# A change to a kernel

A Trainium2 kernel in raw Bass. Each change is traced through the code before it is run; then its result is given, and at the end why.

## The inputs

From the reference program:

~~~python
D_MODEL = 1024
BATCH = 1
SEQ = 512
DEPTH = 1
CHUNK = 64
EPS = 1e-6
D_MIX = D_MODEL
ATT_HEADS = 8
ATT_KV_HEADS = 2
ATT_HEAD_DIM = 64
ATT_REP = ATT_HEADS // ATT_KV_HEADS
WINDOW = 128
WIN_CHUNKS = WINDOW // CHUNK
ATT_WIDTH = ATT_HEADS * ATT_HEAD_DIM
KV_WIDTH = ATT_KV_HEADS * ATT_HEAD_DIM
SGU_WIDTH = D_MIX - ATT_WIDTH
SGU_GROUPS = 4
SGU_GROUP_DIM = SGU_WIDTH // SGU_GROUPS
SGU_LEN = 128
IN_WIDTH = ATT_WIDTH + 2 * KV_WIDTH + 2 * SGU_WIDTH
PEER_HEADS = 8
N_KEYS = 128
N_EXPERTS = N_KEYS * N_KEYS
PEER_TOPK = 16
D_KEY = 256
D_HALF = D_KEY // 2
PEER_TOKEN_BLOCK = 128
kernel_name = "hybrid_swa_sink_gmlp_peer_block"
_drawn_inputs = setup_inputs
def setup_inputs(seed: int = 0) -> dict:
    key = jax.random.key(seed)
    ks = jax.random.split(key, 20)
    D = D_MODEL
    nrm = lambda k, shape, s: jax.random.normal(k, shape, jnp.float32) * s
    gain = lambda k: 1.0 + nrm(k, (DEPTH, D), 0.05)
    return {
        "x": nrm(ks[0], (BATCH, SEQ, D), 1.0),
        "c": nrm(ks[1], (BATCH, D), 1.0),
        "w_ada": nrm(ks[2], (DEPTH, D, 6 * D), 0.5 * D ** -0.5),
        "b_ada": nrm(ks[3], (DEPTH, 6 * D), 0.01),
        "g_pre_mix": gain(ks[4]),
        "g_post_mix": gain(ks[5]),
        "g_pre_ffn": gain(ks[6]),
        "g_post_ffn": gain(ks[7]),
        "w_in": nrm(ks[8], (DEPTH, D, IN_WIDTH), D ** -0.5),
        "attn_sinks": nrm(ks[9], (DEPTH, ATT_HEADS), 1.0),
        "sgu_norm": 1.0 + nrm(ks[10], (DEPTH, SGU_WIDTH), 0.05),
        "sgu_w": nrm(ks[11], (DEPTH, SGU_GROUPS, SGU_LEN, SGU_LEN), SGU_LEN ** -0.5),
        "sgu_b": 1.0 + nrm(ks[12], (DEPTH, SGU_GROUPS, SGU_LEN), 0.1),
        "w_out": nrm(ks[13], (DEPTH, D_MIX, D), D_MIX ** -0.5),
        "peer_query": nrm(ks[14], (DEPTH, D, PEER_HEADS * D_KEY), D ** -0.5),
        "peer_keys": nrm(ks[15], (DEPTH, PEER_HEADS, 2, N_KEYS, D_HALF), D_HALF ** -0.5),
        "peer_down": nrm(ks[16], (DEPTH, N_EXPERTS, D), D ** -0.5),
        "peer_up": nrm(ks[17], (DEPTH, N_EXPERTS, D), D ** -0.5),
    }
def setup_inputs(seed=0):
    import zlib
    import numpy as np
    out = dict(_drawn_inputs(seed))
    spreads = {}
    factors = {'g_post_ffn': 4.136, 'attn_sinks': 4.288}
    for name, (base, spread) in spreads.items():
        noise = np.random.default_rng([zlib.crc32(name.encode()), seed]).standard_normal(out[name].shape)
        drawn = base * np.exp(spread * noise) if base else spread * noise
        out[name] = __import__('jax').numpy.asarray(drawn.astype(out[name].dtype))
    for name, factor in factors.items():
        out[name] = (out[name] * factor).astype(out[name].dtype)
    return out
~~~

## The kernel

This version passes the check below. Parts that the changes do not touch are left out, as marked.

~~~python
from contextlib import ExitStack
import concourse.bass as bass
from concourse import mybir
F32 = mybir.dt.float32
F32R = mybir.dt.float32r
U32 = mybir.dt.uint32
ALU = mybir.AluOpType
ACT = mybir.ActivationFunctionType
AXX = mybir.AxisListType.X
P = 128
D = 1024
T = 512
KT = D // P
# ... lines 14 to 18 left out
SGU = D - ATT
GROUPS = SGU // P
IN_W = ATT + 2 * KVW + 2 * SGU
K_AT, V_AT = ATT, ATT + KVW
U_AT, SV_AT = ATT + 2 * KVW, ATT + 2 * KVW + SGU
PH = 8
TOPK = 16
KEYS = 128
TILES = KEYS
EPS = 1e-6
LOWEST = -3.0e38
ADA_COLUMN_A = [2, 3, 0, 1]
ADA_ROW_1 = [4, 5]
ADA_COLUMN_B = [8, 9, 6, 7]
ADA_ROW_2 = [10, 11]
ADA_ORDER = ADA_COLUMN_A + ADA_ROW_1 + ADA_COLUMN_B + ADA_ROW_2
ADA_SLOTS, ADA_PIECES = 3, 4
SH1, SC1, SH2, SC2 = 0, 8, 24, 32
# ... lines 37 to 43 stand in the diff
HEAD_STEPS = 3 * 20 + 12
TB = 8
BY_ACT = 2
GB = NB - 1
TD = GB * P
PICKS = PH * TOPK
ROWS_16, ROWS_4 = 3, 8
AT_4 = ROWS_16 * TOPK
AT_1 = AT_4 + (ROWS_4 - ROWS_16) * 4
SUMS = AT_1 + TOPK - ROWS_4
OUTS = 2 * GB
IN_FRONT, PER_HEAD, AT_PICKS, BETWEEN = 4, 5, 10, 3
TURNS, AFTER = TD // (2 * TB), 4
PICKS_G = IN_FRONT + PER_HEAD * (PH - 1) + AT_PICKS
FIRST_G = PICKS_G + BETWEEN
AFTER_G = FIRST_G + TURNS
EARLY = AFTER_G + AFTER
# ... lines 61 to 63 left out
SLOTS = 3
# ... lines 65 to 67 left out
def rounds_plan():
    steps, late = [], 0
    for r in range(ROUNDS):
# ... lines 71 to 74 left out
        for half in range(2):
            if r:
                steps.append(("D", a + half))
            for _ in range((quota + 1 - half) // 2):
# ... lines 79 to 84 left out
UPS = [n for kind, n in PLAN if kind == "U"]
# ... lines 86 to 89 left out
AHEAD = 2
# ... lines 91 to 95 left out
DOTS_EARLY = DOTS_ROUTING + DOTS_TURNS
# ... lines 97 to 109 left out
def row_use(n):
    return sum(row_slot(m) == row_slot(n) for m in range(n + 1))
# ... lines 112 to 119 left out
    first = LAST_DOT + 2
# ... lines 121 to 125 left out
def ada_use(n):
    return sum(ada_slot(m) == ada_slot(n) for m in range(n + 1))
# ... lines 128 to 135 left out
    def wait(self, but=0):
# ... lines 137 to 151 left out
def build_block(nc, x, c, w_ada, b_ada, g_pre_mix, g_post_mix, g_pre_ffn, g_post_ffn, w_in, attn_sinks,
                sgu_norm, sgu_w, sgu_b, w_out, peer_query, peer_keys, peer_down, peer_up, down_t, keys_t, w_q, out):
    ctx = ExitStack()
    with ctx:
# ... lines 156 to 164 left out
        modc = kept("modc", [48])
        scale1 = kept("scale1", [KT])
# ... lines 167 to 173 left out
        hThi = Region(nc, x1_at, kept.at)("hThi", [KT, T], F32R)
# ... lines 175 to 195 left out
        hT = r("hT", [KT, T])
        hTlo = Region(nc, hT_at, r.at)("hTlo", [KT, T], F32R)
        w_in_at = r.at
        w_in_sb = r("w_in_sb", [KT, IN_W])
        w_lo = Region(nc, w_in_at, r.at)("w_lo", [KT, IN_W], F32R)
# ... lines 201 to 316 left out
        for k in range(2):
            r = Region(nc, stage_at + k * KEYS * CHUNK_T * 4, stage_at + (k + 1) * KEYS * CHUNK_T * 4)
            for g in range(2):
                gate[g].append(r(f"gate{g}_{k}", [CHUNKS, GSET, CHUNK_T]))
# ... lines 321 to 327 left out
        bank = [ctx.enter_context(nc.psum_tensor(f"bank{i}", [P, 512], F32)) for i in range(8)]
# ... lines 329 to 340 left out
        def w_part(i):
            if W_SV <= i < W_U:
                rows = slice(2 * (i - W_SV), 2 * (i - W_SV) + 2)
                return rows, slice(SV_AT, SV_AT + SGU), whi_sv[:, rows, :]
            rows = slice(0, KT)
            if i == W_K:
                return rows, slice(K_AT, K_AT + KVW), whi_k[:]
            if i == W_V:
                return rows, slice(V_AT, V_AT + KVW), whi_v[:]
            if i < W_V:
                return rows, slice((i - W_Q) * P, (i - W_Q + 1) * P), whi_q[i - W_Q][:]
            at = (i - W_U) * P
            return rows, slice(U_AT + at, U_AT + at + P), whi_u[:, :, at:at + P]
        def out_half(q, s):
            return slice(2 * q, 2 * q + 2), slice(s * 512, s * 512 + 512)
        def halves_of(b):
            return (1, 0) if b == NB - 1 else (0, 1)
        def mixed(b, s):
            return 2 * b + halves_of(b).index(s) + 1
# ... lines 360 to 368 left out
        ada_in = [[sem(f"ada_in{i}_{q}") for q in range(ADA_PIECES)] for i in range(ADA_SLOTS)]
# ... lines 370 to 375 left out
        gate_in = [[sem(f"gate_in{g}_{i}") for i in range(2)] for g in range(2)]
# ... lines 377 to 381 left out
        pe_rows, pe_wT, pe_ada, pe_h1, pe_z = (sem(n) for n in ("pe_rows", "pe_wT", "pe_ada", "pe_h1", "pe_z"))
# ... lines 383 to 388 left out
        act_hhi, act_w, dve_hlo, dve_w = (sem(n) for n in ("act_hhi", "act_w", "dve_hlo", "dve_w"))
        act_silu, act_ss, act_root, act_h1, act_z, act_sv = (
            sem(n) for n in ("act_silu", "act_ss", "act_root", "act_h1", "act_z", "act_sv"))
# ... lines 392 to 401 left out
        dve_ms, dve_rms1, dve_mod, dve_h1, dve_wT = (
            sem(n) for n in ("dve_ms", "dve_rms1", "dve_mod", "dve_h1", "dve_wT"))
# ... lines 404 to 417 left out
        def _(sp):
# ... lines 419 to 433 left out
            sp.dma_start(w_in_sb[:, :, ATT:U_AT], w_in_v[:, :, ATT:U_AT]).then_inc(w_kv_in, 16)
            sp.dma_start(w_in_sb[:, :, 0:ATT], w_q.rearrange("(k p) n -> p k n", p=P)).then_inc(w_q_in, 16)
# ... lines 436 to 441 left out
            sp.dma_start(w_in_sb[:, :, SV_AT:], w_in_v[:, :, SV_AT:]).then_inc(w_sv_in, 16)
            load_ada(5)
            load_ada(6)
            sp.dma_start(w_in_sb[:, :, U_AT:SV_AT], w_in_v[:, :, U_AT:SV_AT]).then_inc(w_u_in, 16)
# ... lines 446 to 534 left out
            for kind, n in PLAN:
# ... lines 536 to 541 left out
                elif u < TILES:
# ... lines 543 to 554 left out
            for n, b in enumerate((GB, 0, 1, 2)):
                for s in range(2):
                    half = slice(s * 512, s * 512 + 512)
# ... lines 558 to 561 left out
        def _(gp):
# ... lines 563 to 576 left out
            def split_wq(h, s):
                gp.wait_ge(act_wq, 2 * h + s + 1)
                gp.tensor_tensor(wqlo[s][:], wq[s][:], wqhi[s][:].bitcast(F32), ALU.subtract).then_inc(wq_lo, 1)
            def measure_hits(h):
# ... lines 581 to 585 left out
                for s in range(2):
                    gp.tensor_tensor(hit[s][:], pairf[h % 2][:, s].unsqueeze(3).broadcast_to([P, NB, TOPK, TOPK]),
                                     iota[:, 0:TOPK].unsqueeze(1).unsqueeze(1).broadcast_to([P, NB, TOPK, TOPK]),
                                     ALU.subtract).then_inc(pool_off, 1)
# ... lines 590 to 639 left out
        def _(act):
# ... lines 641 to 645 left out
            for b in range(NB):
                act.wait_ge(x_in[b], 16)
                act.activation(xn1[:, b, :], x1[:, b, :], ACT.Square, accum_out=ssq[:, b:b + 1]).then_inc(act_ss, 1)
            act.wait_ge(dve_ms, 1)
            act.activation(root[:, 0:NB], ssq[:, 0:NB], ACT.Sqrt).then_inc(act_root, 1)
            act.wait_ge(dve_rms1, 1)
            act.wait_ge(zeros_ok, 3)
            for b in range(NB):
                act.activation(xn1[:, b, :], x1[:, b, :], ACT.Identity, bias=kT[:, 0:1],
                               scale=root[:, b:b + 1]).then_inc(act_xn1, 1)
            def w_hi(i):
                rows_i, columns_i, hi = w_part(i)
                act.activation(hi, w_in_sb[:, rows_i, columns_i], ACT.Copy).then_inc(act_w, 1)
# ... lines 659 to 672 stand in the diff
                w_hi(i)
            act.wait_ge(pe_wT, 1)
            w_hi(W_V)
            def scores_out(b):
                if b >= 2:
                    act.wait_ge(pe_pt, 2 * b - 2)
                for s in range(2):
                    act.wait_ge(pe_s, 2 * b + s + 1)
                    act.activation(s_sb[b % 2][:, 4 * s:4 * s + 4, :].rearrange("p h k -> p (h k)"),
                                   bank[1 + s][:], ACT.Copy).then_inc(act_s, 1)
            def exps(b):
                act.wait_ge(dve_sub, 2 * b + 2)
                for k in range(HEADS):
                    act.activation(s_sb[b % 2][:, k, :], s_sb[b % 2][:, k, :], ACT.Exp, bias=amin[:, k:k + 1],
                                   accum_out=asum[:, k:k + 1]).then_inc(act_exp, 1)
                act.activation(asink[b % 2][:], asink[b % 2][:], ACT.Exp).then_inc(act_exp, 1)
            def transposed_out(b):
                if b >= 2:
                    act.wait_ge(pe_o, b - 1)
                for s in range(2):
                    act.wait_ge(pe_pt, 2 * b + s + 1)
                    act.activation(pT[b % 2][:, 4 * s:4 * s + 4, :].rearrange("p h k -> p (h k)"),
                                   bank[3 + s][:], ACT.Copy).then_inc(act_pt, 1)
            def attended_out(b):
                act.wait_ge(pe_o, b + 1)
# ... lines 698 to 703 stand in the diff
                    act.activation(kT[:, CHUNK:], got[:], ACT.Copy).then_inc(act_z, 1)
                elif m < Z_V:
                    act.activation(qT[:, m - Z_Q, :], got[:], ACT.Copy, scale=HD ** -0.5).then_inc(act_z, 1)
                elif m == Z_V:
                    act.activation(vT[:, CHUNK:], got[:], ACT.Copy).then_inc(act_z, 1)
                elif m == Z_VS:
                    act.activation(v[:].rearrange("p b n -> p (b n)"), got[:], ACT.Copy)
                    act.activation(vs[:].rearrange("p b n -> p (b n)"), bank[4][:], ACT.Copy).then_inc(act_z, 1)
                elif m < Z_U:
                    act.activation(sv[:, m - Z_SV, :], got[:], ACT.Gelu, accum_out=svsum[:, m - Z_SV:m - Z_SV + 1]).then_inc(act_z, 1)
                else:
                    act.activation(uT[:, m - Z_U, :], got[:], ACT.Gelu).then_inc(act_z, 1)
                if m == Z_Q + 1:
# ... lines 717 to 719 left out
                elif m == Z_V:
# ... lines 721 to 723 left out
                elif m == Z_SV:
                    scores_out(0)
                elif m == Z_SV + 1:
                    exps(0)
                    scores_out(1)
                elif m == Z_SV + 2:
                    transposed_out(0)
                    exps(1)
                elif m == Z_SV + 3:
                    attended_out(0)
                    scores_out(2)
                elif m == Z_U:
                    transposed_out(1)
                    exps(2)
                elif m == Z_U + 1:
                    attended_out(1)
                    scores_out(3)
                    for b in range(NB):
                        act.wait_ge(dve_center, b + 1)
                        if b:
                            act.wait_ge(act_sv, b)
                        act.activation(ajunk, sv[:, b, :], ACT.Square,
                                       accum_out=ssq[:, 4 + b:5 + b]).then_inc(act_sv, 1)
                elif m == Z_U + 2:
                    transposed_out(2)
# ... lines 749 to 764 stand in the diff
            out_hi(3, 1)
            act.wait_ge(act_o, NB)
            act.wait_ge(dve_sgu, GROUPS)
            heads_hi(0)
            heads_hi(1)
            for q in range(4):
                out_hi(q, 0)
            for b in range(2, NB):
                heads_hi(b)
            def weights_hi(h, halves, first=False):
                for s in halves:
                    act.wait_ge(wq_in[s], 16 * h + 16)
                    if not first:
                        act.wait_ge(pe_q, 2 * h - 1 + s)
                    act.activation(wqhi[s][:], wq[s][:], ACT.Copy).then_inc(act_wq, 1)
            def down_hi(n, s, first=False):
# ... lines 781 to 783 left out
                act.activation(dhi[s][:], down_tile(n)[:], ACT.Copy).then_inc(act_dhi, 1)
# ... lines 785 to 792 left out
            def queries_out(h, halves, first=False):
                for s in halves:
# ... lines 795 to 797 left out
                    act.activation(pqT[s][:], bank[1 + s][:], ACT.Copy).then_inc(act_q, 1)
            def scores_of_out(h, halves, first=False):
                for s in halves:
# ... lines 801 to 803 left out
                    act.activation(score[s][:].rearrange("p b k -> p (b k)"), bank[3 + s][:],
                                   ACT.Copy).then_inc(act_sc, 1)
            def hits_of(h, s):
# ... lines 807 to 810 left out
                act.activation(flat, flat, ACT.Relu, bias=ones[:, 0:1], scale=-1.0).then_inc(act_hit, 1)
# ... lines 812 to 827 left out
            def h2_hi(b):
                act.wait_ge(dve_htmp, KT * (b + 1))
                act.activation(h2hi[:, :, b * P:(b + 1) * P], htmp[b % 2][:], ACT.Copy).then_inc(act_h2, 1)
# ... lines 831 to 851 left out
            for s in range(2):
                act.wait_ge(pe_hn, s + 1)
                act.activation(h2nat[:, s * 512:s * 512 + 512], bank[3 + s][:], ACT.Copy).then_inc(act_hn, 1)
# ... lines 855 to 862 left out
            for h in range(1, PH):
# ... lines 864 to 873 left out
                if h == PH - 1:
                    act.wait_ge(dve_bsub, 1)
                    best_exp(slice(0, PH - 1))
# ... lines 877 to 885 left out
            best_exp(slice(PH - 1, PH))
# ... lines 887 to 891 left out
            for k in range(3):
                act.wait_ge(pe_pick, k + 1)
                act.activation(pickT[:, k, :], bank[4 + k][:, 0:TD], ACT.Copy).then_inc(act_pick, 1)
            act.wait_ge(act_pick, 3)
            act.wait_ge(dve_ids, PH)
            def hot_rows(m, u):
                for k in range(TB - BY_ACT, TB):
                    act.activation(onehot2[u][:, k, :], iota[:], ACT.Abs, bias=pickT[:, 1, m * TB + k:m * TB + k + 1],
                                   scale=-1.0).then_inc(act_away, 1)
                act.wait_ge(act_away, BY_ACT * (m + 1))
                own = onehot2[u][:, TB - BY_ACT:, :]
                act.activation(own, own, ACT.Relu, bias=ones[:, 0:1], scale=-1.0).then_inc(act_hot, 1)
            def gates_out(w, i, u):
                for s in range(2):
                    act.wait_ge(pe_g, 4 * (TURNS_C * w + i) + 2 * u + s + 1)
                    act.activation(
                        stage[w % 2][:, :, i * (2 * TB) + u * TB + 4 * s:i * (2 * TB) + u * TB + 4 * s + 4],
                        bank[1 + 2 * u + s][:].rearrange("p (t i) -> p i t", t=4),
                        ACT.Copy).then_inc(act_g, 1)
            def store_chunk(w, keys_1, signal):
                act.dma_start(gates_dram[w, :, keys_1, :], stage[w % 2][:, keys_1, :]).then_inc(signal, 16)
            def store_turns(w):
                act.wait_ge(act_g, (w + 1) * (CHUNK_T // 4))
                if w < CHUNKS - 1:
                    store_chunk(w, slice(0, KEYS), stored[w % 2])
                else:
                    store_chunk(w, slice(0, 16), stored_part[0])
                    store_chunk(w, slice(EARLY, EARLY + 16), stored_part[0])
                    store_chunk(w, slice(16, EARLY), stored_part[1])
                    store_chunk(w, slice(EARLY + 16, KEYS), stored_part[1])
# ... lines 922 to 937 left out
            def act_hi(u):
# ... lines 939 to 942 left out
                act.activation(ahi[j][:], gelu[j][:], ACT.Copy).then_inc(act_ahi, 1)
            def up_hi(u):
# ... lines 945 to 948 left out
                act.activation(uhi[j][:], up[j][:], ACT.Copy).then_inc(act_uhi, 1)
# ... lines 950 to 966 left out
            for k, (kind, n) in enumerate(PLAN):
# ... lines 968 to 971 left out
                elif u < TILES:
# ... lines 973 to 982 left out
            for b in range(GB):
                for s in range(2):
# ... lines 985 to 988 left out
                    if s == 0:
                        act.wait_ge(act_ss, NB + 3 * NB + 2 * b + 2)
                        act.activation(ssq[:, 24 + b:25 + b], ssq[:, 24 + b:25 + b], ACT.Identity, bias=eps[:],
                                       scale=1.0 / D).then_inc(act_half, 1)
                act.wait_ge(act_half, b + 1)
                act.wait_ge(act_ss, NB + 3 * NB + 2 * b + 3)
                act.activation(root[:, 16 + b:17 + b], ssq[:, 28 + b:29 + b], ACT.Sqrt, bias=ssq[:, 24 + b:25 + b],
                               scale=1.0 / D).then_inc(act_root, 1)
        @block.vector
        def _(ve):
            ch = Chain(ve, dve)
            def mean_square(dst, src, width):
                return ve.tensor_scalar(dst, src, 1.0 / width, EPS, ALU.mult, ALU.add)
# ... lines 1002 to 1004 left out
            def multiply_ada(n, between=None):
                if n >= 2:
                    ve.wait_ge(pe_ada, n - 1)
                a, dst = ada[ada_slot(n)], part[n % 2]
                for k in range(KT):
# ... lines 1010 to 1013 left out
                    if k < 2:
                        ch.mark(ve.tensor_scalar(dst[:, k, :], a[:, k, :], c_col[:, k:k + 1], None, ALU.mult))
# ... lines 1016 to 1018 left out
                    ch.mark(ve.scalar_tensor_tensor(out=dst[:, k % 2, :], in0=a[:, k, :], scalar=c_col[:, k:k + 1],
                                                    in1=dst[:, k % 2, :], op0=ALU.mult, op1=ALU.add))
                ch.wait()
                ve.tensor_tensor(dst[:, 0, :], dst[:, 0, :], dst[:, 1, :], ALU.add).then_inc(dve_ada, 1)
# ... lines 1023 to 1025 left out
            got = bank[6][:].rearrange("p (g i) -> p g i", g=GROUPS)
            ch.link(ve.tensor_copy(wT[0:CHUNK, :, :], got[0:CHUNK]))
            ve.tensor_copy(wT[CHUNK:P, :, CHUNK:P], got[CHUNK:P, :, CHUNK:P]).then_inc(dve_wT, 1)
            def w_low(i):
                rows_i, columns_i, hi = w_part(i)
                ve.wait_ge(act_w, i + 1)
                ve.tensor_tensor(w_lo[:, rows_i, columns_i], w_in_sb[:, rows_i, columns_i], hi.bitcast(F32),
                                 ALU.subtract).then_inc(dve_w, 1)
            def square_of_x():
                ve.wait_ge(act_ss, NB)
                mean_square(ssq[:, 0:NB], ssq[:, 0:NB], D).then_inc(dve_ms, 1)
            def add_bias(first):
                ch.mark(ve.tensor_tensor(modc[:, first:first + KT], bank[0][:, first:first + KT],
                                         columns[:, ROW_B + first:ROW_B + first + KT], ALU.add))
            def make_scale(dst, first, row_g):
                return ve.scalar_tensor_tensor(out=dst[:], in0=modc[:, first:first + KT], scalar=1.0,
                                               in1=columns[:, row_g:row_g + KT], op0=ALU.add, op1=ALU.mult)
# ... lines 1043 to 1051 stand in the diff
            ch.wait()
            make_scale(scale1, SC1, ROW_G1).then_inc(dve_mod, 1)
# ... lines 1054 to 1068 stand in the diff
                half = gg[:, s * 512:s * 512 + 512]
                ve.tensor_tensor(half, bank[7][:], half, ALU.add).then_inc(dve_gg, 1)
            def softmax_front(b):
                s = s_sb[b % 2]
                sink = asink[b % 2]
                ve.wait_ge(act_s, 2 * b + 2)
                if b == 0:
                    ch.link(ve.memset(s[0:CHUNK, :, 0:CHUNK], LOWEST))
                ch.link(ve.tensor_reduce(out=amax[:], in_=s[:], axis=AXX, op=ALU.max))
                ch.link(ve.tensor_tensor(amax[:], amax[:], sinks[:], ALU.max))
                ve.tensor_tensor(sink[:], sinks[:], amax[:], ALU.subtract).then_inc(dve_sub, 1)
                ve.tensor_scalar(amin[:], amax[:], -1.0, None, ALU.mult).then_inc(dve_sub, 1)
            def softmax_back(b):
# ... lines 1082 to 1086 left out
            def spatial(g):
                ve.wait_ge(pe_sgu, g + 1)
                ve.wait_ge(act_z, Z_U + g + 1)
                dst = catT[:, 4 + g, :]
                ch.link(ve.tensor_tensor(dst.rearrange("p (b i) -> p b i", b=NB),
                                         bank[SGU_BANKS[g]][:].rearrange("p (b i) -> p b i", b=NB),
                                         sgub[:, g].unsqueeze(1).broadcast_to([P, NB, P]), ALU.add))
                ve.tensor_tensor(dst, dst, uT[:, g, :], ALU.mult).then_inc(dve_sgu, 1)
            w_low(W_Q)
            w_low(W_Q + 1)
            w_low(W_Q + 2)
            multiply_ada(4)
            w_low(W_Q + 3)
            w_low(W_V)
# ... lines 1101 to 1104 left out
            for i in range(W_SV, W_U):
                w_low(i)
# ... lines 1107 to 1110 left out
            w_low(W_U)
            w_low(W_U + 1)
# ... lines 1113 to 1116 left out
            w_low(W_U + 2)
            w_low(W_U + 3)
# ... lines 1119 to 1122 left out
            ve.wait_ge(act_z, Z_U)
# ... lines 1124 to 1133 left out
            for b in range(NB):
                ve.scalar_tensor_tensor(out=sv[:, b, :], in0=sv[:, b, :], scalar=root[:, 4 + b:5 + b], in1=sgun[:],
                                        op0=ALU.mult, op1=ALU.mult).then_inc(dve_vn, 1)
            softmax_back(3)
            for g in range(GROUPS):
                spatial(g)
            def out_lo(q, s):
                rows_q, half = out_half(q, s)
                ve.wait_ge(act_w, W_PARTS + 4 * (1 - s) + q + 1)
                ve.tensor_tensor(wo_lo[:, rows_q, half], w_out_sb[:, rows_q, half], wo_hi[s][:, rows_q, :].bitcast(F32),
                                 ALU.subtract).then_inc(dve_w, 1)
            def heads_lo(b):
                tokens = slice(b * P, (b + 1) * P)
# ... lines 1147 to 1155 stand in the diff
                out_lo(q, 0)
            heads_lo(2)
            ve.wait_ge(gp_in, 32)
            ve.wait_ge(dve_gg, 4)
            for gg, gp in ((gg1, gp1), (gg2, gp2)):
                ch.mark(ve.tensor_tensor(gg[:], gg[:], gp[:], ALU.mult))
            def mix_norms(b, between=None):
                ve.wait_ge(act_ss, NB + 3 * b + 2)
                ch.link(ve.tensor_tensor(ssq[:, 16 + b:17 + b], ssq[:, 8 + 2 * b:9 + 2 * b], ssq[:, 9 + 2 * b:10 + 2 * b], ALU.add))
                mean_square(ssq[:, 16 + b:17 + b], ssq[:, 16 + b:17 + b], D).then_inc(dve_ms, 1)
                ve.wait_ge(act_root, 3 + 2 * b)
                ch.link(ve.reciprocal(root[:, 8 + b:9 + b], root[:, 8 + b:9 + b]))
                for s in range(2):
                    half = slice(s * 512, s * 512 + 512)
# ... lines 1170 to 1182 left out
            def h2_front(b, halves=(0, 1)):
                if b >= 2:
                    ve.wait_ge(dve_h2, b - 1)
                for j in (j for j in range(KT) if j // 4 in halves):
                    if j % 4 == 0:
                        ve.wait_ge(pe_h2, 2 * b + j // 4 + 1)
                    ve.tensor_scalar(htmp[b % 2][:, j, :], bank[5 + j // 4][:, (j % 4) * P:(j % 4 + 1) * P],
                                     scale2[:, j:j + 1], modc[:, SH2 + j:SH2 + j + 1], ALU.mult, ALU.add).then_inc(dve_htmp, 1)
            def h2_lo(b):
                block = slice(b * P, (b + 1) * P)
# ... lines 1193 to 1195 left out
                ve.tensor_tensor(h2lo[:, :, block], htmp[b % 2][:], h2hi[:, :, block].bitcast(F32),
                                 ALU.subtract).then_inc(dve_h2, 1)
            def down_lo(n, s):
                ve.wait_ge(act_dhi, n + 1)
                ve.tensor_tensor(dlo[s][:], down_tile(n)[:], dhi[s][:].bitcast(F32), ALU.subtract).then_inc(dve_dlo, 1)
# ... lines 1201 to 1208 left out
            def query_lo(s):
                ve.wait_ge(act_wq, s + 1)
                ve.tensor_tensor(wqlo[s][:], wq[s][:], wqhi[s][:].bitcast(F32), ALU.subtract).then_inc(wq_lo, 1)
# ... lines 1212 to 1231 left out
            def top16(values, found, places, between):
                for half in range(2):
                    k = slice(8 * half, 8 * half + 8)
                    for b in range(NB):
                        if half == 1:
                            after_the_list(b)
                        elif b == 0:
# ... lines 1239 to 1250 left out
            def next_lo():
                nonlocal next_low
                down_lo(next_low, next_low % 2)
                next_low += 1
            def no_lo():
                pass
            def row_op(n):
# ... lines 1258 to 1262 left out
                elif n == PICKS:
# ... lines 1264 to 1283 left out
            def sums(h, between):
                ch.wait()
                for at, a, a_end, wide in ((0, 0, ROWS_16, TOPK), (AT_4, ROWS_16, ROWS_4, 4), (AT_1, ROWS_4, TOPK, 1)):
                    tall = a_end - a
                    last = ve.tensor_tensor(
# ... lines 1289 to 1297 left out
            def picks_of(h):
# ... lines 1299 to 1312 left out
                ch.link(ve.scalar_tensor_tensor(out=start[:], in0=a, scalar=float(TOPK), in1=start[:],
                                                op0=ALU.mult, op1=ALU.min))
                ch.link(ve.scalar_tensor_tensor(out=start[:], in0=a, scalar=float(AT_1 - ROWS_4), in1=start[:],
                                                op0=ALU.add, op1=ALU.min))
                ve.tensor_tensor(b, place[:], start[:], ALU.subtract).then_inc(dve_pair, 1)
            def best_sub(heads):
                wide = heads.stop - heads.start
                first = best[:, :, heads, 0:1].broadcast_to([P, NB, wide, TOPK])
                ve.tensor_tensor(pick[:, 2, :, heads, :], best[:, :, heads, :], first, ALU.subtract).then_inc(dve_bsub, 1)
            next_lo()
            for h in range(PH):
                last = h == PH - 1
                if last:
# ... lines 1326 to 1334 stand in the diff
                        expert_numbers(h - 2)
                sums(h, next_lo if last else no_lo)
                if last:
                    next_lo()
                    select(h - 1)
                    expert_numbers(h - 1)
                next_lo()
                picks_of(h)
                if not last:
                    next_lo()
                if FIRST_DOTS <= h < PH - 1:
                    for n in range(DOTS_HEAD * (h - FIRST_DOTS), DOTS_HEAD * (h + 1 - FIRST_DOTS)):
                        row_op(n)
                if last:
                    best_sub(slice(PH - 1, PH))
                next_lo()
                if h == 0:
                    next_lo()
                if not last:
                    assert next_low == lows_by_head(h), h
            next_lo()
# ... lines 1356 to 1360 left out
            next_lo()
            next_lo()
# ... lines 1363 to 1366 left out
            next_lo()
# ... lines 1368 to 1378 left out
            for u in range(2):
                hot_rows(u, u)
                if u == 0:
                    next_lo()
# ... lines 1383 to 1393 left out
            def activations(u):
                j = u % SLOTS
                got = gelu[j] if UPS[u] < EARLY else gel[UPS[u] % 2]
                if UPS[u] < EARLY:
                    ve.wait_ge(gel_in[j], 16 * sum(UPS[m] < EARLY for m in range(j, u + 1, SLOTS)))
# ... lines 1399 to 1404 left out
                ve.tensor_tensor(gelu[j][:].rearrange("p (w t) -> p w t", w=CHUNKS),
                                 got[:].rearrange("p (w t) -> p w t", w=CHUNKS),
                                 gate[g][k % 2][:, :, UPS[u] % GSET, :], ALU.mult).then_inc(dve_act, 1)
            def act_lo(u):
                j = u % SLOTS
                ve.wait_ge(act_ahi, u + 1)
                ve.tensor_tensor(alo[j][:], gelu[j][:], ahi[j][:].bitcast(F32), ALU.subtract).then_inc(dve_alo, 1)
            def up_lo(u):
                j = u % SLOTS
                ve.wait_ge(act_uhi, u + 1)
                ve.tensor_tensor(ulo[j][:], up[j][:], uhi[j][:].bitcast(F32), ALU.subtract).then_inc(dve_ulo, 1)
# ... lines 1416 to 1426 left out
            u, done = AHEAD, DOTS_EARLY
            for k, (kind, n) in enumerate(PLAN):
                if kind == "U" and u < TILES:
                    activations(u)
                for m in range(done, rows_by_step(k)):
                    row_op(m)
                    done = m + 1
                if kind == "D" and n + 2 < TILES:
                    down_lo(n + 2, n % 2)
                elif kind == "U" and u < TILES:
                    parts_lo(u)
                    u += 1
            assert done == ROW_OPS
            def residual(b, weighed, at):
                for s in range(2):
                    half = slice(s * 512, s * 512 + 512)
# ... lines 1443 to 1451 left out
            for b in range(GB):
# ... lines 1453 to 1455 left out
                for s in range(2):
                    half = slice(s * 512, s * 512 + 512)
# ... lines 1458 to 1464 left out
        def _(pe):
# ... lines 1466 to 1472 left out
            def ada_chunk(n):
                pe.wait_ge(dve_ada, n + 1)
                if n in (4, 5, 10, 11):
                    if n != 4:
                        pe.wait_ge(dve_gg, {5: 1, 10: 2, 11: 3}[n])
                    last = pe.matmul(bank[7][:], ones[:], part[n % 2][:, 0, :], start=True, stop=True)
                else:
                    for j in range(4):
                        col = 4 * ADA_ORDER[n] + j
                        last = pe.matmul(bank[0][:, col:col + 1], part[n % 2][:, 0, j * P:(j + 1) * P],
                                         ones[:, 0:1], start=True, stop=True)
                last.then_inc(pe_ada, 1)
            def transpose_x(j):
                for b in range(NB):
                    last = pe.transpose(bank[H1_BANKS[j]][:, b * P:(b + 1) * P], xn1[:, b, j * P:(j + 1) * P], ident[:])
                last.then_inc(pe_h1, 1)
            for n in range(2):
                ada_chunk(n)
            pe.wait_ge(act_xn1, NB)
            pe.wait_ge(dve_wT, 1)
# ... lines 1493 to 1501 stand in the diff
                for s in range(2):
                    side = slice(s * HD, (s + 1) * HD)
                    for j in range(4):
                        for q in range(2):
                            at = b * P + q * CHUNK
                            last = pe.matmul(bank[1 + s][q * CHUNK:(q + 1) * CHUNK, j * P:(j + 1) * P],
                                             qT[side, j, at:at + CHUNK], kT[side, at:at + P], start=True, stop=True)
                    last.then_inc(pe_s, 1)
            def transpose_probs(b):
                pe.wait_ge(dve_p, b + 1)
                if b >= 1:
                    pe.wait_ge(act_o, b)
                for s in range(2):
# ... lines 1515 to 1520 left out
                    for q in range(2):
                        last = pe.matmul(bank[3][(h % 2) * HD:(h % 2 + 1) * HD, (h // 2) * P + q * CHUNK:(h // 2) * P + (q + 1) * CHUNK],
                                         (v if q else vs)[:, b, (h // 4) * HD:(h // 4 + 1) * HD],
                                         pT[b % 2][:, h, q * CHUNK:(q + 1) * CHUNK], start=True, stop=True)
                last.then_inc(pe_o, 1)
            def mix_positions(g):
                pe.wait_ge(dve_vn, NB)
                if g == 2:
                    pe.wait_ge(dve_sgu, 1)
                for b in range(NB):
                    last = pe.matmul(bank[SGU_BANKS[g]][:, b * P:(b + 1) * P], sv[:, b, g * P:(g + 1) * P], wT[:, g, :],
                                     start=True, stop=True)
                last.then_inc(pe_sgu, 1)
# ... lines 1534 to 1550 stand in the diff
                lo = w_lo[:, :, columns_i]
                pe.wait_ge(dve_w, i + 1)
# ... lines 1553 to 1558 stand in the diff
                tokens = slice(b * P, (b + 1) * P)
                lo = w_lo[:, :, SV_AT:SV_AT + SGU]
                for k in range(KT):
                    if b == 0 and k % 2 == 0:
                        pe.wait_ge(dve_w, W_SV + k // 2 + 1)
                    pe.matmul(got[:], hThi[:, k, tokens], whi_sv[:, k, :], start=k == 0, stop=False)
# ... lines 1565 to 1577 stand in the diff
                    last = feature_product(got, W_V)
                elif m >= Z_U:
                    last = feature_product(got, W_U + m - Z_U)
                elif m >= Z_SV:
                    last = token_product(got, m - Z_SV)
                else:
                    pe.wait_ge(act_z, Z_VS)
                    for to, at in ((got, CHUNK), (bank[4], 0)):
# ... lines 1586 to 1592 stand in the diff
                    scores(0)
                elif m == Z_SV + 1:
                    scores(1)
                elif m == Z_SV + 2:
                    transpose_probs(0)
                elif m == Z_SV + 3:
                    attend(0)
# ... lines 1600 to 1605 stand in the diff
                    ada_chunk(Z_ADA[m])
                elif m == Z_U + 2:
                    transpose_probs(2)
                elif m == Z_U + 3:
                    attend(2)
            pe.wait_ge(act_z, Z_JOBS - 1)
            mix_positions(0)
            pe.wait_ge(act_s, 2 * NB)
            mix_positions(1)
            transpose_probs(3)
            mix_positions(2)
            pe.wait_ge(act_z, Z_JOBS)
            mix_positions(3)
# ... lines 1619 to 1627 left out
            def mix_out(b, s):
                tokens, half = slice(b * P, (b + 1) * P), slice(s * 512, s * 512 + 512)
                got = bank[1 + 2 * (b % 2) + s]
# ... lines 1631 to 1634 left out
                for k in range(KT):
                    if b < 2 and k % 2 == 0:
                        pe.wait_ge(dve_w, W_PARTS + 4 * (1 - s) + k // 2 + 1)
                    pe.matmul(got[:], cat_hi[b][:, k, :], wo_hi[s][:, k, :], start=k == 0, stop=False)
                    pe.matmul(got[:], cat_hi[b][:, k, :], wo_lo[:, k, half], start=False, stop=False)
                    last = pe.matmul(got[:], low[:, k, :], wo_hi[s][:, k, :], start=False, stop=k == KT - 1)
# ... lines 1641 to 1750 left out
            def up_part(j, q, first=False, last=False):
                got = bank[1 + q]
                tokens, half = slice((q // 2) * P, (q // 2 + 1) * P), slice((q % 2) * 512, (q % 2) * 512 + 512)
                pe.matmul(got[:], ahi[j][:, tokens], uhi[j][:, half], start=first, stop=False)
                pe.matmul(got[:], ahi[j][:, tokens], ulo[j][:, half], start=False, stop=False)
                return pe.matmul(got[:], alo[j][:, tokens], uhi[j][:, half], start=False, stop=last)
            def multiply_up(u):
                pe.wait_ge(dve_alo, u + 1)
                pe.wait_ge(dve_ulo, u + 1)
                for q in range(OUTS):
                    done = up_part(u % SLOTS, q, first=u == 0)
                done.then_inc(pe_u, 1)
            def multiply_last_ups():
# ... lines 1764 to 1766 left out
                for b in range(GB):
                    for q in (2 * b, 2 * b + 1):
                        for u in last:
                            done = up_part(u % SLOTS, q, last=u == last[1])
                        done.then_inc(pe_y, 1)
            pe.wait_ge(act_g, TD // 4)
            u = 0
            for kind, n in PLAN:
                if kind == "D":
                    multiply_down(n, n % 2)
                elif u < TILES - 2:
# ... lines 1778 to 1799 left out
~~~

## The check

Each version is built for the chip and then run in the instruction-level simulator with its race detector on. The run must end, and the outputs must be finite and agree with the reference within bounds. A version can fail by a data race, a semaphore race, a deadlock, NaN or inf, wrong values, a read of memory that it has not written, or a refusal by the build. The simulator fills memory that was never written with NaN and refuses most reads of bytes that still belong to an earlier tile.

## Change 1, to the kernel above

~~~diff
--- before.py
+++ after.py
@@ -37,7 +37,8 @@
 ROW_C, ROW_B, ROW_G1, ROW_G2, VECS = 0, 8, 56, 64, 72
 Z_K, Z_Q, Z_V, Z_VS, Z_SV, Z_U, Z_JOBS = 0, 1, 5, 6, 7, 11, 15
 Z_BANKS = [6, 5, 1, 2, 3] + [5, 6] * 5
-H1_BANKS = [5, 6, 1, 2, 3, 4, 7, 5]
+H1_BANKS = [1, 5, 6, 2, 3, 4, 7, 5]
+H1_DVE = (2, 0, 4)
 SGU_BANKS = [5, 2, 5, 6]
 Z_ADA = {2: 4, 5: 5, 6: 6, 7: 7, 9: 8, 10: 9, 11: 10, 12: 11}
 W_K, W_Q, W_V, W_SV, W_U, W_PARTS = 0, 1, 5, 6, 10, 14
@@ -659,14 +660,24 @@
             act.wait_ge(w_kv_in, 16)
             w_hi(W_K)
             act.wait_ge(dve_mod, 1)
-            for j in range(0, KT, 2):
-                act.wait_ge(pe_h1, j + 2)
-                act.activation(hT[:, j + 1, :], bank[H1_BANKS[j + 1]][:], ACT.Identity,
-                               bias=modc[:, SH1 + j + 1:SH1 + j + 2], scale=scale1[:, j + 1:j + 2]).then_inc(act_h1, 1)
-                act.wait_ge(dve_h1, j // 2 + 1)
+            def strip(j, dst):
+                return act.activation(dst[:, j, :], bank[H1_BANKS[j]][:], ACT.Identity,
+                                      bias=modc[:, SH1 + j:SH1 + j + 1], scale=scale1[:, j:j + 1])
+            def strip_hi(j):
+                if j in H1_DVE:
+                    act.wait_ge(dve_h1, H1_DVE.index(j) + 1)
+                else:
+                    act.wait_ge(act_h1, j - sum(i < j for i in H1_DVE) + 1)
                 act.activation(hThi[:, j, :], hT[:, j, :], ACT.Copy).then_inc(act_hhi, 1)
-                act.wait_ge(act_h1, j // 2 + 1)
-                act.activation(hThi[:, j + 1, :], hT[:, j + 1, :], ACT.Copy).then_inc(act_hhi, 1)
+            act.wait_ge(pe_h1, 1)
+            strip(0, hThi).then_inc(act_hhi, 1)
+            for j in range(1, KT):
+                if j not in H1_DVE:
+                    act.wait_ge(pe_h1, j + 1)
+                    strip(j, hT).then_inc(act_h1, 1)
+                    if j - 1 in H1_DVE and j > 1:
+                        strip_hi(j - 1)
+                    strip_hi(j)
             act.wait_ge(w_q_in, 16)
             act.wait_ge(dve_ada, 4)
             for i in range(W_Q, W_V):
@@ -698,6 +709,8 @@
                 act.activation(catT[:, 0:4, b * P:(b + 1) * P],
                                bank[3][:].rearrange("p (h q) -> p h q", h=4), ACT.Copy).then_inc(act_o, 1)
             for m in range(Z_JOBS):
+                if m == Z_U + 3:
+                    attended_out(2)
                 act.wait_ge(pe_z, m + 1)
                 got = bank[Z_BANKS[m]]
                 if m == Z_K:
@@ -749,16 +762,14 @@
                     act.wait_ge(dve_ms, 2)
                     act.activation(root[:, 4:8], ssq[:, 4:8], ACT.Sqrt).then_inc(act_root, 1)
                     exps(3)
-                elif m == Z_U + 3:
-                    attended_out(2)
             def out_hi(q, s):
                 rows_q, half = out_half(q, s)
                 act.activation(wo_hi[s][:, rows_q, :], w_out_sb[:, rows_q, half], ACT.Copy).then_inc(act_w, 1)
             def heads_hi(b):
                 act.activation(cat_hi[b][:], catT[:, :, b * P:(b + 1) * P], ACT.Copy).then_inc(act_cat, 1)
             act.wait_ge(w_out_in, 32)
+            transposed_out(3)
             out_hi(0, 1)
-            transposed_out(3)
             out_hi(1, 1)
             out_hi(2, 1)
             attended_out(3)
@@ -1043,9 +1054,15 @@
             multiply_ada(1, between=square_of_x)
             ve.wait_ge(act_root, 1)
             ve.reciprocal(root[:, 0:NB], root[:, 0:NB]).then_inc(dve_rms1, 1)
+            def key_low(first, signal):
+                _, columns_i, hi = w_part(W_K)
+                rows_i = slice(first, first + KT // 2)
+                ve.tensor_tensor(w_lo[:, rows_i, columns_i], w_in_sb[:, rows_i, columns_i], hi[:, rows_i, :].bitcast(F32),
+                                 ALU.subtract).then_inc(signal, 1)
             for n in range(2, 4):
                 multiply_ada(n)
-            w_low(W_K)
+            ve.wait_ge(act_w, W_K + 1)
+            key_low(0, dve_hlo)
             ve.wait_ge(pe_ada, 4)
             add_bias(SC1)
             add_bias(SH1)
@@ -1054,15 +1071,22 @@
             ve.wait_ge(dve_mod, 1)
             def h1_lo(j):
                 ve.wait_ge(act_hhi, j + 1)
+                if j == 0:
+                    ve.wait_ge(dve_h1, H1_DVE.index(0) + 1)
                 ve.tensor_tensor(hTlo[:, j, :], hT[:, j, :], hThi[:, j, :].bitcast(F32), ALU.subtract).then_inc(dve_hlo, 1)
-            for j in range(0, KT, 2):
+            def h1_strip(j):
                 ve.wait_ge(pe_h1, j + 1)
                 ve.tensor_scalar(hT[:, j, :], bank[H1_BANKS[j]][:], scale1[:, j:j + 1],
                                  modc[:, SH1 + j:SH1 + j + 1], ALU.mult, ALU.add).then_inc(dve_h1, 1)
-                if j:
-                    h1_lo(j - 2)
-                    h1_lo(j - 1)
-            for j in range(KT - 2, KT):
+            h1_strip(2)
+            ve.wait_ge(act_hhi, 1)
+            h1_strip(0)
+            h1_lo(0)
+            h1_lo(1)
+            h1_strip(4)
+            h1_lo(2)
+            key_low(KT // 2, dve_w)
+            for j in range(3, KT):
                 h1_lo(j)
             def gate_half(n, gg, s):
                 ve.wait_ge(pe_ada, n + 1)
@@ -1147,9 +1171,10 @@
                 ve.wait_ge(act_cat, b + 1)
                 ve.tensor_tensor(cat_lo[:, :, tokens] if b else cat_lo0[:], catT[:, :, tokens], cat_hi[b][:].bitcast(F32),
                                  ALU.subtract).then_inc(dve_cat, 1)
-            for q in range(4):
+            for q in range(3):
                 out_lo(q, 1)
             heads_lo(0)
+            out_lo(3, 1)
             heads_lo(1)
             ve.wait_ge(pe_mix, 1)
             for q in range(4):
@@ -1326,9 +1351,11 @@
                     best_sub(slice(0, PH - 1))
                 for s in range(2):
                     ve.wait_ge(act_sc, 2 * h + s + 1)
+                    if last and s:
+                        next_lo()
                     top16(lambda b: score[s][:, b, :], lambda b: top[:, s, b, :], lambda b: topi[:, s, b, :],
                           next_lo if last and s else no_lo)
-                    if h or s:
+                    if (h or s) and not (last and s):
                         next_lo()
                     if h >= 2 and s == 1 - last:
                         select(h - 2)
@@ -1493,9 +1520,9 @@
             for j in range(4):
                 transpose_x(j)
             ada_chunk(2)
+            ada_chunk(3)
             for j in range(4, KT - 1):
                 transpose_x(j)
-            ada_chunk(3)
             def scores(b):
                 if b >= 1:
                     pe.wait_ge(act_s, 2 * b)
@@ -1534,17 +1561,19 @@
             def key_product(got):
                 _, columns_i, hi = w_part(W_K)
                 lo = w_lo[:, :, columns_i]
-                pe.wait_ge(dve_w, W_K + 1)
+                pe.wait_ge(dve_hlo, 1)
                 for k in range(KT):
                     pe.wait_ge(act_hhi, k + 1)
+                    if k == KT // 2:
+                        pe.wait_ge(dve_w, W_K + 1)
                     if k == 2:
                         transpose_x(KT - 1)
                     pe.matmul(got[:], hi[:, k, :], hThi[:, k, :], start=k == 0, stop=False)
                     pe.matmul(got[:], lo[:, k, :], hThi[:, k, :], start=False, stop=False)
                     if k:
-                        pe.wait_ge(dve_hlo, k)
+                        pe.wait_ge(dve_hlo, k + 1)
                         pe.matmul(got[:], hi[:, k - 1, :], hTlo[:, k - 1, :], start=False, stop=False)
-                pe.wait_ge(dve_hlo, KT)
+                pe.wait_ge(dve_hlo, KT + 1)
                 return pe.matmul(got[:], hi[:, KT - 1, :], hTlo[:, KT - 1, :], start=False, stop=True)
             def feature_product(got, i):
                 _, columns_i, hi = w_part(i)
@@ -1553,6 +1582,17 @@
                 for k in range(KT):
                     pe.matmul(got[:], hi[:, k, :], hThi[:, k, :], start=k == 0, stop=False)
                     pe.matmul(got[:], hi[:, k, :], hTlo[:, k, :], start=False, stop=False)
+                    done = pe.matmul(got[:], lo[:, k, :], hThi[:, k, :], start=False, stop=k == KT - 1)
+                return done
+            def first_query_product(got):
+                _, columns_i, hi = w_part(W_Q)
+                lo = w_lo[:, :, columns_i]
+                pe.wait_ge(act_w, W_Q + 1)
+                for k in range(KT):
+                    pe.matmul(got[:], hi[:, k, :], hThi[:, k, :], start=k == 0, stop=False)
+                    pe.matmul(got[:], hi[:, k, :], hTlo[:, k, :], start=False, stop=False)
+                pe.wait_ge(dve_w, W_Q + 1)
+                for k in range(KT):
                     done = pe.matmul(got[:], lo[:, k, :], hThi[:, k, :], start=False, stop=k == KT - 1)
                 return done
             def token_product(got, b):
@@ -1565,13 +1605,15 @@
                     pe.matmul(got[:], hThi[:, k, tokens], lo[:, k, :], start=False, stop=False)
                     done = pe.matmul(got[:], hTlo[:, k, tokens], whi_sv[:, k, :], start=False, stop=k == KT - 1)
                 return done
-            pe.wait_ge(act_h1, 1)
+            pe.wait_ge(dve_h1, 1)
             for m in range(Z_JOBS):
                 if m >= 5:
                     pe.wait_ge(act_z, max(m - 4, 2) if m < Z_SV else m - 1)
                 got = bank[Z_BANKS[m]]
                 if m == Z_K:
                     last = key_product(got)
+                elif m == Z_Q:
+                    last = first_query_product(got)
                 elif m < Z_V:
                     last = feature_product(got, W_Q + m - Z_Q)
                 elif m == Z_V:
@@ -1586,7 +1628,7 @@
                         for b in range(NB):
                             last = pe.transpose(to[:, b * P:(b + 1) * P], vT[:, at + b * P:at + (b + 1) * P], ident[:])
                 last.then_inc(pe_z, 1)
-                if m in Z_ADA and m != Z_U + 1:
+                if m in Z_ADA and m < Z_U:
                     ada_chunk(Z_ADA[m])
                 if m == Z_SV:
                     pe.wait_ge(act_z, Z_SV)
@@ -1600,6 +1642,7 @@
                     scores(2)
                 elif m == Z_U:
                     transpose_probs(1)
+                    ada_chunk(Z_ADA[m])
                 elif m == Z_U + 1:
                     attend(1)
                     scores(3)
~~~

### Trace

1. Hunks in order.
- `H1_BANKS` is permuted to [1,5,6,2,3,4,7,5] and `H1_DVE = (2, 0, 4)` is new.
- ACT: strip 0 goes from PSUM straight into `hThi`. ACT strips 1, 3, 5, 6, 7 and copies 1..7 to `hThi` (`act_h1`, `act_hhi`, `dve_h1`).
- ACT: `attended_out(2)` moves before the `pe_z` wait of job 14.
- ACT: `transposed_out(3)` moves before `out_hi(0, 1)`.
- DVE: the key `w_lo` is split in halves, signalled on `dve_hlo` and `dve_w`.
- DVE: strips 2, 0, 4 are interleaved with `h1_lo`.
- DVE: `out_lo(3, 1)` moves after `heads_lo(0)`.
- DVE: in the last head, one `next_lo` moves before `top16`.
- PE: `ada_chunk(3)` moves before transposes 4..6.
- PE: `key_product` gets new thresholds, and `first_query_product` is new.
- PE: the opening wait becomes `dve_h1` 1, and `ada_chunk(10)` moves after `transpose_probs(1)`.

2. ACT strips by hand.
- Strip 0 waits `pe_h1` 1; hhi=1.
- j=1: `pe_h1` 2, act_h1=1. `strip_hi(1)` waits 1-1+1=1; hhi=2. The `j > 1` guard skips `strip_hi(0)`.
- j=3: `pe_h1` 4, act_h1=2. `strip_hi(2)` waits `dve_h1` 1; hhi=3. `strip_hi(3)` waits 3-2+1=2; hhi=4.
- j=5: act_h1=3. `strip_hi(4)` waits `dve_h1` 3; hhi=5. `strip_hi(5)` waits 5-3+1=3; hhi=6.
- j=6 waits 4, hhi=7; j=7 waits 5, hhi=8.

Every hhi value matches its row, and the DVE strips issue in the order 2, 0, 4 that `index` assumes.

3. Does strip 0 overwrite live bytes? `hThi` lies at `x1_at`, over x1, which ACT reads for xn1. Strip 0 waits `pe_h1` 1, and PE put `pe.wait_ge(act_xn1, NB)` before its first transpose, so all x1 reads shown are complete. `modc` and `scale1` are covered by `act.wait_ge(dve_mod, 1)`. The operand is legal: ACT may read PSUM, and the F32R SBUF destination is the type the Copy already wrote.

4. DVE side. `hTlo` starts at `hT_at`, so `h1_lo(j)` works in place over hT row j.
- `h1_strip(2)` waits `pe_h1` 3.
- `h1_strip(0)` waits `act_hhi` 1. Both engines read bank 1 for row 0, and that wait keeps the reads apart; without it the page on PSUM describes a collision even between readers.
- `h1_lo(0)` reads what DVE itself just wrote. The Trainium skill's page on VectorE perf modes warns that DRAIN does not make this safe; `ve.wait_ge(dve_h1, H1_DVE.index(0) + 1)` is 2, exactly strip 0.
- `h1_lo(1)` waits hhi 2, after ACT's `act_h1` wait.
- `h1_lo(2)` waits hhi 3 and `h1_lo(4)` hhi 5; both follow ACT's `dve_h1` waits. ACT has then finished reading each row that is overwritten.

Row 0 is never copied from hT by ACT. Numerically, row 0's high part comes from ACT's affine and its low part is DVE's value minus that, so the sum is DVE's value. A tiny rounding difference lands in the low part.

5. Key weights. `w_lo` overlays `w_in_sb`. `ve.wait_ge(act_w, W_K + 1)` precedes both halves, so ACT's read of the K columns is over. `key_low(0, dve_hlo)` gives hlo=1 for rows 0..3; `key_low(4, dve_w)` gives dve_w=1 for rows 4..7. The next `w_low(W_Q)` gives 2, as before. Only DVE raises each semaphore in the printed lines.

6. `key_product`. It opens with `dve_hlo` 1. At k=1 it waits hhi 2 and hlo 2, which is `h1_lo(0)`. At k=3, hlo 4 is `h1_lo(2)`. At k=4, `dve_w` 1 comes before `lo[:, 4, :]`. At k=7, hlo 8 is `h1_lo(6)`; the end waits 9, `h1_lo(7)`. The total is 1+8=9, so it is met.

Could it hang? `h1_lo(2)` sits behind `h1_strip(4)`, which needs `pe_h1` 5, a transpose queued before the product. `key_low(4)` needs only hhi 3. Row 7's transpose goes out at k=2 before PE's `dve_hlo` 3 wait. No cycle.

7. Banks.
- Job 0 writes bank 6, now row 2, read by DVE only. `pe.wait_ge(dve_h1, 1)` is precisely that strip.
- Row 7 reuses bank 5, held by row 1; PE has waited hhi 3 and strip 1 completed before hhi 2.
- Job 1 writes bank 5 after hhi 8.
- Job 2 writes bank 1 after hlo 9, past both readers.
- Banks 2 and 3 are likewise past. Bank 7 (row 6) is read before hhi 7, well before `ada_chunk(4)`.
- The first four transposes use the same set {1,2,5,6} as before, behind the same two waits.

8. `ada_chunk(3)` earlier: it waits `dve_ada` 4, and DVE reaches `multiply_ada(3)` needing only `pe_ada` 2. `ve.wait_ge(pe_ada, 4)` guards bank 0. No dependency on transposes 4..6.

9. `first_query_product`. The hi operand is behind `act_w` 2, and hThi and hTlo are behind the end of the key product. The lo loop is behind `dve_w` 2. `start` occurs at the first matmul only and `stop` at the last, in one bank with no other group.

10. `attended_out(2)` before job 14. It waits `pe_o` 3, from `attend(2)`, which PE issues after job 14. Job 14 needs `act_z` 13, given by ACT's m=12; `transposed_out(2)` ran at m=13. After `attend(2)`, PE wants `act_z` 14, from m=13. `act_z` 15 is needed only before `mix_positions(3)`. `transpose_probs(3)` wants `act_o` 3, now earlier. This closes without a cycle, though lines 1515-1520 are left out.

11. `transposed_out(3)` first needs `pe_pt` 8, so `dve_p` 4, so `exps(3)`, which ACT ran at m=13. PE and DVE reach it through `dve_vn` and `act_s` 8, none depending on `out_hi`. pT[1] is released by `pe_o` 2, which its wait covers.

12. `out_lo(3, 1)` remains the fourth `dve_w` of its set, so `mix_out` thresholds hold. `heads_lo(0)` waits `act_cat` 1; ACT gets there after `dve_sgu` 4, already issued by DVE. The placement of `cat_lo0` is left out. `w_out_sb` half 0 and `wo_hi` are still read later, so it cannot safely have shared those even before.

13. `ada_chunk(10)` after `transpose_probs(1)`. PE now waits `dve_p` 2 before raising `pe_ada` to 11. `multiply_ada(11)` needs only `pe_ada` 10, given at m=10. A hang would need DVE's `gate_half(10)` before `softmax_back(1)`; lines 1119-1133 are left out. `ada_chunk(11)` was already behind `attend(1)`, so nothing printed contradicts the order.

14. `next_lo` in the last head. Before: calls inside `top16`, then one after. Now: one before, then those inside; the total is equal and `next_low` still rises in order. Each call waits `act_dhi n+1`. A hang would need the shifted `down_hi` to sit behind an ACT wait on this `top16`. Lines 864-885 and 1239-1250 are left out. `best_exp` on ACT waits `dve_bsub` 1, issued before this loop.

15. Weighing. All printed thresholds agree. The riskiest new access is DVE's `h1_lo(0)` and bank 1's double reader, closed by `ve.wait_ge(dve_h1, H1_DVE.index(0) + 1)` and `ve.wait_ge(act_hhi, 1)`. The remaining doubt is a deadlock in the hidden order of steps 13 and 14. The forecast is a pass.

Verdict before the run: it passes the check (chance of passing: 84 in 100).

### Result

The version passed the check. It also gave the right result on a Trainium2 chip.

## Why change 1 passed

A near version failed with a data race:

~~~text
PsumBankConflict: PSUM bank conflict (core 0): DVE READ(bank6) and the earlier Activation READ(bank6) both use PSUM bank 6, partitions 0-31, and nothing orders them: the earlier instruction is Activation instruction #15 and engine DVE is only synchronized with Activation instructions through #14.
Prior Instruction I-2726 : ACT Activation wait:S[pe_h1]>=1 out=[dt.float32r@hThi_61_set:[[4096, 128], [1, 512]]] in=[dt.float32@bank6_set:[[512, 128], [1, 512]], dt.float32@modc_53_set:[[48, 128], [1, 1]], dt.float32@scale1_54_set:[[8, 128], [1, 1]], 0] func=ActivationFunctionType.Identity  update:S[act_hhi]++1
[cut]
~~~

From that version to this one:

~~~diff
--- before.py
+++ after.py
@@ -38,6 +38,6 @@
 Z_K, Z_Q, Z_V, Z_VS, Z_SV, Z_U, Z_JOBS = 0, 1, 5, 6, 7, 11, 15
 Z_BANKS = [6, 5, 1, 2, 3] + [5, 6] * 5
-H1_BANKS = [6, 5, 1, 2, 3, 4, 7, 5]
-H1_DVE = (0, 2, 4)
+H1_BANKS = [1, 5, 6, 2, 3, 4, 7, 5]
+H1_DVE = (2, 0, 4)
 SGU_BANKS = [5, 2, 5, 6]
 Z_ADA = {2: 4, 5: 5, 6: 6, 7: 7, 9: 8, 10: 9, 11: 10, 12: 11}
@@ -1073,5 +1073,5 @@
                 ve.wait_ge(act_hhi, j + 1)
                 if j == 0:
-                    ve.wait_ge(dve_h1, 1)
+                    ve.wait_ge(dve_h1, H1_DVE.index(0) + 1)
                 ve.tensor_tensor(hTlo[:, j, :], hT[:, j, :], hThi[:, j, :].bitcast(F32), ALU.subtract).then_inc(dve_hlo, 1)
             def h1_strip(j):
@@ -1079,6 +1079,7 @@
                 ve.tensor_scalar(hT[:, j, :], bank[H1_BANKS[j]][:], scale1[:, j:j + 1],
                                  modc[:, SH1 + j:SH1 + j + 1], ALU.mult, ALU.add).then_inc(dve_h1, 1)
+            h1_strip(2)
+            ve.wait_ge(act_hhi, 1)
             h1_strip(0)
-            h1_strip(2)
             h1_lo(0)
             h1_lo(1)
@@ -1520,7 +1521,7 @@
                 transpose_x(j)
             ada_chunk(2)
+            ada_chunk(3)
             for j in range(4, KT - 1):
                 transpose_x(j)
-            ada_chunk(3)
             def scores(b):
                 if b >= 1:
@@ -1628,5 +1629,5 @@
                             last = pe.transpose(to[:, b * P:(b + 1) * P], vT[:, at + b * P:at + (b + 1) * P], ident[:])
                 last.then_inc(pe_z, 1)
-                if m in Z_ADA and m != Z_U + 1:
+                if m in Z_ADA and m < Z_U:
                     ada_chunk(Z_ADA[m])
                 if m == Z_SV:
@@ -1642,4 +1643,5 @@
                 elif m == Z_U:
                     transpose_probs(1)
+                    ada_chunk(Z_ADA[m])
                 elif m == Z_U + 1:
                     attend(1)
~~~

The place most easily broken is bank 1, which holds row 0 and has two readers. ACT runs `strip(0, hThi)` and DVE runs `h1_strip(0)`. The `pe_h1` waits in front of them order both after the transpose but do not order one read against the other.

The rule is in the message and on the Trainium skill's PSUM page: two engines may not access one bank and quadrant at once, even when both only read. `ve.wait_ge(act_hhi, 1)` holds DVE until ACT's strip completes, because that instruction itself raises `act_hhi`.

In the near version row 0 sat in bank 6, and DVE issued `h1_strip(0)` first, with no such wait. The message names ACT's read of bank 6 that writes `hThi` and raises `act_hhi`. The DVE instruction is not printed, but the code leaves `h1_strip(0)`: in that version `h1_strip(2)` read bank 1, and `h1_lo(0)` then waited for `act_hhi` 1, which orders every later DVE read after ACT's. DVE was synchronized with Activation only through #14, and that read was #15.

With the order now 2, 0, 4, row 2 lies in bank 6 and has one reader. `pe.wait_ge(dve_h1, 1)` therefore frees bank 6 for job 0. `ve.wait_ge(dve_h1, H1_DVE.index(0) + 1)` waits for 2, so `h1_lo(0)` reads a finished row. In `key_product` the offset of one from `key_low(0, dve_hlo)` is matched up to `KT + 1`, which is 9.

The trace in hindsight. The forecast was right. Step 4 decided it, by finding both readers of bank 1 and the wait between them; step 7 recounted the banks correctly.

Step 11 is loose at "first needs `pe_pt` 8": with b = 3 the waits are `pe_o` 2, then `pe_pt` 7, then 8, so 8 is the last and not the first. Its conclusion stands, since `transpose_probs(3)` makes both `pe_pt` increments after `dve_p` 4.

Step 12 guessed the placement of `cat_lo0` and did not cover the second half of `w_out_sb`, which `out_lo(3, 1)` now reads after `heads_lo(0)`. Steps 10, 13 and 14 also rested partly on left-out lines. The pass settles their deadlock doubts and shows no overlap that damaged this run.

To carry over. When a row computed by one engine is given a second reader on another engine straight from PSUM, check that a completion semaphore orders the two reads of that bank, and recount every semaphore index that the new issue order shifts.
